# A change to a kernel

A Trainium2 kernel in raw Bass. Each change is traced through the code before it is run; then its result is given, and at the end why.

## The inputs

From the reference program:

~~~python
D_MODEL = 1024
BATCH = 1
SEQ = 256
DEPTH = 1
GRID_W = 64
CTX_LEN = 256
NH_M = 4
DQK_M = D_MODEL // 8
DV_M = D_MODEL // 4
MLSTM_CHUNK = 128
NH_D = 8
DH_D = D_MODEL // 16
Q_BLOCK = 128
ROPE_BASE = 10000.0
N_EXPERTS = 32
TOP_K = 4
D_FF = D_MODEL
SWIGLU_LIMIT = 7.0
SWIGLU_ALPHA = 1.702
EXPERT_BLOCK = 128
NORM_EPS = 1e-6
SPLIT_SIZES = (NH_M * DQK_M, NH_M * DQK_M, NH_M * DV_M, 4 * NH_M, NH_M * DV_M,
               NH_D * 2 * DH_D, NH_D * 2 * DH_D, NH_D * 2 * DH_D, D_MODEL, D_MODEL)
IN_COLS = sum(SPLIT_SIZES)
DEPTH_2 = 2
N_META = 16
BLOCK = 128
PAD = BLOCK - N_META
D_RNN = D_MODEL
LRU_BLOCKS = 8
LRU_BS = D_RNN // LRU_BLOCKS
LRU_C = 8.0
CONV_A = 4
N_Q_HEADS = 16
N_KV_HEADS = 2
HEAD_DIM = 64
Q_PER_KV = N_Q_HEADS // N_KV_HEADS
WINDOW = 128
Q_DIM = N_Q_HEADS * HEAD_DIM
KV_DIM = N_KV_HEADS * HEAD_DIM
EVEN_IN = 2 * D_RNN + Q_DIM + 2 * KV_DIM
EVEN_MIX = D_RNN + Q_DIM
D_SSM = 2 * D_MODEL
SSD_HEADDIM = 64
SSD_HEADS = D_SSM // SSD_HEADDIM
def setup_inputs(seed=0):
    out = dict(first_inputs(seed))
    for name, value in second_inputs(seed + 1).items():
        if name != "x":
            out[name + "_2"] = value
    return out
def setup_inputs(seed=0):
    import zlib
    import numpy as np
    out = dict(_drawn_inputs(seed))
    spreads = {}
    factors = {'mlstm_norm_g': 15.088,
     'diff_norm_g': 9.536,
     'router_b': 3.156,
     'exp_b1': 8.0,
     'exp_b2': 37.553,
     'l0_lru_b_a_2': 40.372,
     'l0_lru_b_x_2': 8.0,
     'l0_ffn_conv_b_2': 5.439,
     'l1_ssm_conv_b_2': 7.747,
     'l1_ffn_conv_b_2': 8.0,
     'norm2_g': 2.673}
    for name, (base, spread) in spreads.items():
        noise = np.random.default_rng([zlib.crc32(name.encode()), seed]).standard_normal(out[name].shape)
        drawn = base * np.exp(spread * noise) if base else spread * noise
        out[name] = jnp.asarray(drawn.astype(out[name].dtype))
    for name, factor in factors.items():
        out[name] = (out[name] * factor).astype(out[name].dtype)
    return out
~~~

## The kernel

This version passes the check below. Parts that the changes do not touch are left out, as marked.

~~~python
import math
from contextlib import ExitStack
import concourse.bass as bass
from concourse import mybir
import numpy as np
F32 = mybir.dt.float32
I32 = mybir.dt.int32
U32 = mybir.dt.uint32
ALU = mybir.AluOpType
ACT = mybir.ActivationFunctionType
AX_X = mybir.AxisListType.X
P = 128
D = 1024
KT = D // P
T = 256
TT = T // P
EPS = 1e-6
NH_M, DV_M = 4, 256
NH_D, DH_D = 8, 64
LAM_INIT = 0.8 - 0.6 * math.exp(-0.3 * 0)
GRID_W, ROPE_BASE = 64, 10000.0
NE, TOPK, FF = 32, 4, 1024
# ... lines 23 to 28 stand in the diff
SLOPES = [2.0 ** (-8.0 * (i + 1) / HEADS2) for i in range(HEADS2)]
FF2 = 2816
FT = FF2 // P
DS = 2 * D
# ... lines 33 to 37 left out
SEG = [0, 272, 416]
STRIP = 432
R = 6
UW = 2048
NL = 2
def layout(items):
    at, out = 0, {}
    for name, n in items:
        out[name] = (at, n)
        at += n
# ... lines 48 to 54 stand in the diff
    ("d_skip", ST), ("gnorm", ST), ("f1_pre", 8), ("f1_post", 8), ("f1_cw", 3 * 44), ("f1_cb", 44)])
CONST, NCONST = layout([
    ("ident", P), ("ones", P), ("before", P), ("perm", P), ("mask", 2 * 512), ("cos", T), ("sin", T),
    ("slot", SLOTS), ("iota", NE), ("slope", HEADS2), ("pen", 3 * L), ("causal", STRIP), ("eps", 1)])
PEN_OFF = -1.0e30
def constants():
    out = np.zeros((P, NCONST), np.float32)
    def put(name, value):
        at, n = CONST[name]
        out[:, at:at + n] = np.asarray(value, np.float32).reshape(-1, n)
# ... lines 65 to 77 left out
    row, col = t[0] // GRID_W, t[0] % GRID_W
# ... lines 79 to 103 left out
def columns(a):
    a = np.asarray(a, np.float32).reshape(-1, P)
    return a.T
def pack_params(i):
    out = np.zeros((P, NPARAM), np.float32)
    def put(name, value):
        at, n = PARAM[name]
        out[:, at:at + n] = np.asarray(value).reshape(-1, n)
    both = np.stack([i["c"][0], i["c_ctx"]])
    put("c", both.reshape(2, KT, P).transpose(2, 1, 0))
    put("ada_b", columns(i["ada_b"]))
    put("norm1_g", columns(i["norm1_g"]))
    put("norm2_g", columns(i["norm2_g"]))
    put("final_g", columns(i["final_norm_g"]))
    put("mnorm_g", columns(i["mlstm_norm_g"]))
    put("dnorm_g", columns(i["diff_norm_g"]))
    lam = np.zeros((P, 4), np.float32)
    lam[:DH_D] = i["diff_lambda"][0].T
# ... lines 122 to 129 stand in the diff
    put("lru_cb", columns(i["l0_lru_conv_b_2"]))
    put("lru_ba", columns(i["l0_lru_b_a_2"]))
    put("lru_bx", columns(i["l0_lru_b_x_2"]))
    put("lru_lam", columns(i["l0_lru_lambda_2"]))
    put("sinks", i["l0_attn_sinks_2"].reshape(2, 8).T)
    for n in (0, 1):
        put(f"f{n}_pre", columns(i[f"l{n}_ffn_pre_norm_2"]))
        put(f"f{n}_post", columns(i[f"l{n}_ffn_post_norm_2"]))
        put(f"f{n}_cw", columns(i[f"l{n}_ffn_conv_w_2"]).reshape(P, 3, 2, FT).transpose(0, 1, 3, 2))
# ... lines 139 to 160 left out
def lay_out(i):
# ... lines 162 to 170 left out
    out = {
        "xT": tokens(i["x"][0]), "ctxT": tokens(i["ctx"][0]), "metaT": tokens(i["meta_tokens_2"]),
        "params": pack_params(i), "consts": constants(),
        "w_ada": units(i["ada_w"][0]),
        "w_proj": np.concatenate([units(a) for a in (q, k, v, o, dq, dk, dv)]),
        "w_gates": gates.reshape(KT, P, 16).transpose(1, 0, 2),
# ... lines 177 to 184 stand in the diff
        "w_l1": units(w1[:, :3 * DS]),
        "w_dt": w1[:, 3 * DS:].reshape(KT, P, SH).transpose(1, 0, 2),
        "w_l1o": deep_units(i["l1_w_out_2"], 1),
    }
# ... lines 189 to 196 left out
class Chain:
    def __init__(self, eng, sem):
        self.eng, self.sem, self.n = eng, sem, 0
    def __call__(self, ins):
        ins.then_inc(self.sem, 1)
        self.n += 1
        self.eng.wait_ge(self.sem, self.n)
class LoopChain:
    def __init__(self, eng, sem, i, per):
        self.eng, self.sem, self.i, self.per, self.n = eng, sem, i, per, 0
    def __call__(self, ins):
        ins.then_inc(self.sem, 1)
        self.n += 1
        self.eng.wait_ge(self.sem, self.i * self.per + self.n)
    def end(self):
        assert self.n == self.per, self.n
class Count:
    def __init__(self):
        self.unit = self.tile = self.out = self.norm = 0
def program(nc, dram, out):
    with ExitStack() as ctx:
# ... lines 218 to 220 left out
        def sem(name):
            if name not in sems:
                sems[name] = ctx.enter_context(nc.semaphore(name))
            return sems[name]
        ring = sb("ring", [P, R, UW])
        par = sb("par", [P, NPARAM])
# ... lines 227 to 231 left out
        bank = ctx.enter_context(nc.psum_tensor("bank", [P, 8, 512], F32))
# ... lines 233 to 235 left out
        def take(*shape, at=None):
            n = int(np.prod(shape))
            a = Place.at if at is None else at
            if at is None:
                Place.at += n
            Place.top = max(Place.top, a + n)
            assert a + n <= ARENA, (a + n, ARENA)
            v = arena[:, a:a + n]
            if len(shape) == 2:
                v = v.rearrange("p (a b) -> p a b", a=shape[0])
            if len(shape) == 3:
                v = v.rearrange("p (a b c) -> p a b c", a=shape[0], b=shape[1])
            return v
# ... lines 249 to 254 left out
        ident, ones = cst("ident"), cst("ones")
# ... lines 256 to 258 left out
        MOE0 = len(stream)
        EU = 12
# ... lines 261 to 279 left out
                eng.wait_ge(sem("unit_used"), at.unit)
# ... lines 281 to 320 left out
                    mm.then_inc(sem("unit_used"), 1)
                    at.unit += 1
        NB_NORM = 5
        def norm_squares(act, src, dst, tiles=KT):
# ... lines 325 to 387 left out
        PA = take(2, 4, 512, at=work)
# ... lines 389 to 394 left out
        Place.at = 0
        u2T = take(KT, T)
        u2tok = take(TT, D)
        sq2 = take(KT, T)
# ... lines 399 to 422 stand in the diff
        Place.at = 0
        ub = take(KT, L)
        sqb = take(KT, L)
# ... lines 426 to 479 left out
        def _(sp):
            def fill(n, src, width):
                if n >= R:
                    sp.wait_ge(sem("unit_used"), n - R + 1)
                sp.dma_start(ring[:, n % R, 0:width], src).then_inc(sem(f"filled{n % R}"), 16)
            for n, (src, width) in enumerate(stream):
                fill(n, src, width)
            def fill_experts(i, e, filled, used, u0, used0):
# ... lines 488 to 494 stand in the diff
                fill_experts(e, e, "filled", "unit_used", MOE0, MOE0)
            sp.wait_ge(sem("most_known"), 1)
            most = sp.value_load(most_i[0:1, 0:1], min_val=0, max_val=T)
            sp.wait_ge(sem("unit_used"), TAIL0)
            with sp.If(most > SLOTS):
                sp.nop().then_inc(sem("more_used"), R)
# ... lines 501 to 511 left out
        def _(act):
            at = Count()
            chain = Chain(act, sem("act_chain"))
            act.dma_start(par[:, :], dram["params"]).then_inc(sem("par_loaded"), 16)
            act.dma_start(xT, dram["xT"]).then_inc(sem("x_loaded"), 16)
            act.dma_start(ctxT[:, :, :], dram["ctxT"]).then_inc(sem("x_loaded"), 16)
            act.dma_start(con[:, :], dram["consts"]).then_inc(sem("con_loaded"), 16)
            act.dma_start(wg[:, :, :], dram["w_gates"]).then_inc(sem("con_loaded"), 16)
            act.dma_start(wr[:, :, :], dram["w_router"]).then_inc(sem("con_loaded"), 16)
            act.dma_start(wdt[:, :, :], dram["w_dt"]).then_inc(sem("con_loaded"), 16)
            act.dma_start(hT[:, :, 0:META], dram["metaT"]).then_inc(sem("con_loaded"), 16)
# ... lines 523 to 537 left out
            def copy_tiles(n_units, dst, width, func=ACT.Copy, done=None, scale=1.0):
                for n in range(2 * n_units):
                    o, free = tile_out(act, at, n % 2 == 1)
                    act.activation(dst(n), o[:, 0:width], func, scale=scale).then_inc(free, 1)
            def copy_tokens(n_units, dst):
                for n in range(n_units):
                    for t in range(4):
                        o, free = tile_out(act, at, t == 3)
                        act.activation(dst[:, t, n * 256:(n + 1) * 256], o[:, 0:256], ACT.Copy).then_inc(free, 1)
# ... lines 547 to 555 left out
            act.activation(gt1[:, :, :], gt1[:, :, :], ACT.Exp, scale=-1.0).then_inc(sem("gate_exp"), 1)
            act.wait_ge(sem("gates_turned"), 1)
            for d in range(2):
                for kind in range(2):
                    ins = act.activation(grow[0:4, d, kind, :], bank[0:4, 2 * d + kind, :], ACT.Copy)
            ins.then_inc(sem("grow_ready"), 1)
            act.wait_ge(sem("acol_turned"), 1)
            act.activation(acol[:, :, :, :], bank[:, 4, 0:32].rearrange("p (a b c) -> p a b c", a=2, b=4),
                           ACT.Copy).then_inc(sem("acol_ready"), 1)
            def decay(i):
# ... lines 566 to 569 left out
                act.activation(emt[:, i % 2, :], bank[:, 2 + i % 2, T:2 * T], ACT.Exp).then_inc(sem("decay_ready"), 1)
# ... lines 571 to 579 left out
            act.activation(rs8[:, 0:4, :], bank[:, 0:2, :].rearrange("p a (b c) -> p (a b) c", c=T), ACT.Sqrt,
                           bias=cst("eps"), scale=1.0 / DV_M).then_inc(sem("a_root"), 1)
            phase(act, 2)
            act.wait_ge(sem("lam_sums"), 1)
            act.activation(lamc[:, 2:4], bank[:, 4, 0:2], ACT.Exp).then_inc(sem("lam_exp"), 1)
            for h in range(NH_D):
# ... lines 586 to 588 left out
                for j in range(4):
                    ins = act.activation(PA[:, h % 2, j, :], bank[:, j, :], ACT.Exp, bias=nm[:, h % 2, j:j + 1],
                                         scale=DH_D ** -0.5, accum_out=den[:, h % 2, j:j + 1])
                ins.then_inc(sem("probs"), 1)
# ... lines 593 to 600 left out
                act.activation(bout[:, h, :], bank[:, 6 + h % 2, 0:T], ACT.Copy).then_inc(sem("bout_ready"), 1)
# ... lines 602 to 605 left out
            act.activation(rs8[:, :, :], bank[:, 0:4, :].rearrange("p a (b c) -> p (a b) c", c=T), ACT.Sqrt,
                           bias=cst("eps"), scale=1.0 / (2 * DH_D)).then_inc(sem("b_root"), 1)
            phase(act, 4)
            for p in range(4):
                for branch in range(2):
                    for c in range(2):
                        o, free = tile_out(act, at, c == 1)
                        act.activation(sg[:, c, :], o[:, 0:T], ACT.Sigmoid).then_inc(free, 1)
# ... lines 614 to 620 left out
            for k in range(KT):
                act.wait_ge(sem("u2_scaled"), k + 1)
                act.activation(u2T[:, k, :], u2T[:, k, :], ACT.Identity, bias=mod[:, 24 + k, 0:1])\
                   .then_inc(sem("u2_ready"), 1)
            for t in range(TT):
                for b in range(2):
                    act.wait_ge(sem("u2_turned"), 2 * t + b + 1)
                    act.activation(u2tok[:, t, b * 512:(b + 1) * 512], bank[:, 2 * t + b, :], ACT.Copy)\
# ... lines 629 to 666 stand in the diff
            act.wait_ge(sem("x2_ready"), 1)
            norm_squares(act, lambda k: xT[:, k, :], lambda k: sq2[:, k, :])
            norm_root(act, at, rs2, T, D)
            phase(act, 9)
            at.unit = TAIL0
            def pre_norm():
                norm_squares(act, lambda k: hT[:, k, :], lambda k: sqb[:, k, :])
                norm_root(act, at, rsb, L, D)
            def result_tiles(parts):
                for k in range(KT):
# ... lines 677 to 680 left out
                    act.activation(ym[:, k, :], o[:, 0:L], ACT.Copy).then_inc(free, 1)
                norm_root(act, at, rsb, L, D)
            def ffn():
                pre_norm()
                for j in range(FT):
                    if j >= 2:
                        act.wait_ge(sem("ffn_conv"), at.ffn + j - 1)
                    for c in range(2):
                        o, free = tile_out(act, at, c == 1)
                        act.activation(up[:, j % 2, c, 2:], o[:, 0:L], ACT.Copy).then_inc(free, 1)
# ... lines 691 to 698 left out
            act.dma_start(wlru[:, :, :, :], dram["w_lru"]).then_inc(sem("lru_loaded"), 16)
            pre_norm()
            chain(act.activation(lru1[:, :], prm("lru_lam", 0, 8), ACT.Abs))
            act.activation(lru1[:, :], lru1[:, :], ACT.Exp, scale=-1.0).then_inc(sem("lam_exps"), 1)
# ... lines 703 to 705 left out
            for n in range(8):
                o, free = tile_out(act, at, n % 2 == 1)
                act.activation(xr[:, n, 3:], o[:, 0:L], ACT.Copy).then_inc(free, 1)
            for n in range(8):
                o, free = tile_out(act, at, n % 2 == 1)
                act.activation(q0[:, n, :], o[:, 0:L], ACT.Copy).then_inc(free, 1)
            o, free = tile_out(act, at, False)
            act.activation(k0, o[:, 0:L], ACT.Copy).then_inc(free, 1)
            o, free = tile_out(act, at, True)
            act.activation(v0[:, 0:2, :], o[:, 0:2 * P].rearrange("p (a b) -> p a b", a=2), ACT.Copy)
            act.activation(v0[0:META, 2, :], o[0:META, 2 * P:3 * P], ACT.Copy).then_inc(free, 1)
# ... lines 717 to 724 left out
            for n in range(8):
                act.activation(th[:, n, :], rg[:, n, :], ACT.Tanh, scale=lru2[:, n:n + 1]).then_inc(sem("lru_tanh"), 1)
            act.wait_ge(sem("lru_tanh"), 8)
            for n in range(8):
                act.activation(rg[:, n, :], rg[:, n, :], ACT.Exp, scale=nlru[:, n:n + 1]).then_inc(sem("lru_decay"), 1)
# ... lines 730 to 742 left out
            for i in range(HEADS2):
                act.wait_ge(sem("swa_negmax"), i + 1)
                b = i % 2
                for t, (t0, n) in enumerate(TOK):
                    act.activation(sc[0:n, b, t, 0:t0 + n], sc[0:n, b, t, 0:t0 + n], ACT.Exp, bias=snm[0:n, b, t:t + 1],
                                   scale=HD ** -0.5, accum_out=sden[0:n, b, t:t + 1])
# ... lines 749 to 814 left out
        def _(dve):
# ... lines 816 to 823 left out
            chain(dve.tensor_scalar(dg[:, :], prm("dnorm_g", 0, 8), 1.0 - LAM_INIT, None, ALU.mult))
# ... lines 825 to 835 left out
            for t in range(4):
                ins = dve.tensor_tensor(gtok[:, t, :], bank[:, 4, t * 16:(t + 1) * 16], prm("gate_b", 0, 16), ALU.add)
# ... lines 838 to 868 left out
            def decay_args(i):
                h, d = i // 2, i % 2
                dve.wait_ge(sem("m_rows"), i + 1)
                for c in range(4):
                    ins = dve.tensor_scalar(E2[:, i % 2, c, :], bank[:, 2 + i % 2, 0:T], acol[:, d, c, h:h + 1], 0.0,
                                            ALU.add, ALU.min)
                ins.then_inc(sem("arg_ready"), 1)
            def weights(i):
# ... lines 877 to 881 left out
                for b in range(2):
                    ins = dve.scalar_tensor_tensor(
# ... lines 884 to 886 left out
            def divide(i):
# ... lines 888 to 891 left out
                for j in range(2):
                    dst = aout[:, 2 * h + j, :] if d == 0 else tmp[:, j, :]
                    ins = dve.tensor_tensor(dst, bank[:, 4, j * T:(j + 1) * T], dinv, ALU.mult)
# ... lines 895 to 922 left out
            for j in range(2):
                ins = dve.tensor_tensor(lamc[:, j:j + 1], prm("lam_p", 2 * j), prm("lam_p", 2 * j + 1), ALU.mult)
            ins.then_inc(sem("lam_prod"), 1)
# ... lines 926 to 929 left out
            for h in range(NH_D):
                dve.wait_ge(sem("scores"), h + 1)
                for j in range(4):
                    ins = dve.reduce_max(mx[:, j:j + 1], bank[:, j, :], AX_X)
# ... lines 934 to 938 left out
                for qt in range(2):
                    chain(dve.tensor_scalar(PA[:, h % 2, qt, :], PA[:, h % 2, qt, :], rden[:, qt:qt + 1], None, ALU.mult))
                    dve.scalar_tensor_tensor(out=PA[:, h % 2, qt, :], in0=PA[:, h % 2, 2 + qt, :],
                                             scalar=rden[:, 2 + qt:3 + qt], in1=PA[:, h % 2, qt, :],
                                             op0=ALU.mult, op1=ALU.add).then_inc(sem("a_ready"), 1)
# ... lines 944 to 946 left out
            for k in range(KT):
                ins = dve.scalar_tensor_tensor(out=bout[:, k, :], in0=bout[:, k, :], scalar=dg[:, k:k + 1],
# ... lines 949 to 965 left out
            for k in range(8):
                o, free = tile_out(dve, at, k % 2 == 1)
                dve.scalar_tensor_tensor(out=xT[:, k, :], in0=o[:, 0:T], scalar=mod[:, 16 + k, 0:1], in1=xT[:, k, :],
                                         op0=ALU.mult, op1=ALU.add).then_inc(free, 1)
# ... lines 970 to 975 left out
            for t in range(TT):
                chain(dve.tensor_tensor(lg[:, t, :], bank[:, 4, t * NE:(t + 1) * NE], prm("router_b", 0, NE), ALU.add))
                chain(dve.max(top[:, t, :], lg[:, t, :]))
                chain(dve.max_index(topi[:, t, :], top[:, t, :], lg[:, t, :]))
                chain(dve.tensor_copy(topf[:, t, :], topi[:, t, :]))
                dve.tensor_scalar(ntop[:, t:t + 1], top[:, t, 0:1], -1.0, None, ALU.mult).then_inc(sem("top_negated"), 1)
                chain(dve.tensor_scalar(chosen[:, t, :], cst("iota"), topf[:, t, 0:1], None, ALU.is_equal))
                for j in range(1, TOPK):
                    ins = dve.scalar_tensor_tensor(out=chosen[:, t, :], in0=cst("iota"), scalar=topf[:, t, j:j + 1],
                                                   in1=chosen[:, t, :], op0=ALU.is_equal, op1=ALU.add)
# ... lines 986 to 1053 stand in the diff
            for k in range(KT):
                ins = dve.scalar_tensor_tensor(out=xT[:, k, :], in0=yacc[:, k, :], scalar=mod[:, 40 + k, 0:1],
                                               in1=xT[:, k, :], op0=ALU.mult, op1=ALU.add)
            ins.then_inc(sem("x2_ready"), 1)
# ... lines 1058 to 1073 left out
            def conv(dst, src, w, b, taps, last):
                chain(dve.tensor_scalar(dst, src[:, 0:L], w(0), b, ALU.mult, ALU.add))
                for k in range(1, taps):
                    ins = dve.scalar_tensor_tensor(out=dst, in0=src[:, k:k + L], scalar=w(k), in1=dst,
# ... lines 1078 to 1080 left out
                    else:
                        ins.then_inc(last, 1)
# ... lines 1083 to 1137 left out
            def swa_probs(i):
# ... lines 1139 to 1142 left out
                for t, (t0, n) in enumerate(TOK):
                    ins = dve.tensor_scalar(sc[0:n, b, t, 0:t0 + n], sc[0:n, b, t, 0:t0 + n], ssk[0:n, b, t:t + 1],
# ... lines 1145 to 1194 left out
            def ssm_args(h):
# ... lines 1196 to 1203 left out
                for c, (t0, n) in enumerate(TOK):
                    ins = dve.tensor_scalar(dec[0:n, h % 2, SEG[c]:SEG[c] + L - t0],
                                            bank[0:n, 2 + h % 2, SEG[c]:SEG[c] + L - t0],
                                            csc[0:n, c, h:h + 1], 0.0, ALU.add, ALU.min)
                ins.then_inc(sem("ssm_args"), 1)
            def ssm_weights(h):
# ... lines 1210 to 1213 left out
                for c, (t0, n) in enumerate(TOK):
                    seg = slice(SEG[c], SEG[c] + L - t0)
                    ins = dve.scalar_tensor_tensor(out=wts[0:n, h % 2, seg], in0=dec[0:n, h % 2, seg],
                                                   scalar=dtc[0:n, c, h:h + 1], in1=cbm[0:n, (h // 4) % 2, seg],
                                                   op0=ALU.mult, op1=ALU.mult)
                ins.then_inc(sem("ssm_weights"), 1)
# ... lines 1220 to 1247 left out
            at.unit += 2 * KT
            at.out += KT
            post_norm("f1_post")
            phase(dve, 20)
            for n in range(21, LAST_PHASE + 1):
                phase(dve, n)
        @block.gpsimd
# ... lines 1255 to 1261 stand in the diff
                phase(pool, n)
        @block.tensor
        def _(pe):
            at = Count()
# ... lines 1266 to 1294 left out
            mm.then_inc(sem("gates_turned"), 1)
# ... lines 1296 to 1403 left out
            pe.wait_ge(sem("norm_root"), 2)
            pe.matmul(bank[:, 5, 0:NE], cst("before"), chosen[:, 0, :], start=True, stop=True)
            pe.matmul(bank[:, 5, NE:2 * NE], cst("before"), chosen[:, 1, :], start=True, stop=False)
            pe.matmul(bank[:, 5, NE:2 * NE], ones, chosen[:, 0, :], start=False, stop=True)
# ... lines 1408 to 1470 stand in the diff
            at.unit = TAIL0
            norm_sums(pe, at, lambda k: sq2[:, k, :], T)
            phase(pe, 9)
# ... lines 1474 to 1501 left out
            mm.then_inc(sem("unit_used"), 1)
# ... lines 1503 to 1588 left out
            for h in range(SH):
# ... lines 1590 to 1595 left out
                for c, (t0, m) in enumerate(TOK):
                    mm = pe.matmul(bank[s:s + 64, 4 + n % 2, t0:L], xt[0:m, c, h * HD:(h + 1) * HD],
                                   wts[0:m, h % 2, SEG[c]:SEG[c] + L - t0], start=(c == 0), stop=(c == 2),
                                   skip_group_check=True)
# ... lines 1600 to 1622 left out
        chain(dve.scalar_tensor_tensor(out=q, in0=q, scalar=1.0 / n, in1=e, op0=ALU.add, op1=ALU.mult))
    chain(dve.scalar_tensor_tensor(out=q, in0=q, scalar=1.0, in1=s, op0=ALU.add, op1=ALU.mult))
    chain(dve.tensor_scalar(e, q, 2.0, None, ALU.mult))
def kernel(**inputs):
# ... lines 1627 to 1630 left out
    dram = {name: nc.dram_tensor(f"in_{name}", a.shape, F32, kind="ExternalInput").ap()
# ... lines 1632 to 1637 left out
~~~

## The check

Each version is built for the chip and then run in the instruction-level simulator with its race detector on. The run must end, and the outputs must be finite and agree with the reference within bounds. A version can fail by a data race, a semaphore race, a deadlock, NaN or inf, wrong values, a read of memory that it has not written, or a refusal by the build. The simulator fills memory that was never written with NaN and refuses most reads of bytes that still belong to an earlier tile.

## Change 1, to the kernel above

~~~diff
--- before.py
+++ after.py
@@ -23,6 +23,17 @@
 SLOTS = 96
 PASSES = -(-T // SLOTS)
 LIMIT, ALPHA = 7.0, 1.702
+GROUP = 32
+ROUNDS = [[(0, 0), (0, 1), (0, 2), (1, 0)], [(2, 0), (2, 1), (1, 1), (1, 2)], [(3, 0), (3, 1), (3, 2), (2, 2)]]
+def pieces(tasks):
+    out = []
+    for j, (b, g) in enumerate(tasks):
+        if out and out[-1][1] == b and out[-1][2] + out[-1][3] == g:
+            q, b0, g0, n = out.pop()
+            out.append((q, b0, g0, n + 1))
+        else:
+            out.append((j, b, g, 1))
+    return out
 META = 16
 L = META + T
 HEADS2, HD = 16, 64
@@ -48,7 +59,7 @@
     return out, at
 PARAM, NPARAM = layout([
     ("c", 2 * KT), ("ada_b", 48), ("norm1_g", 8), ("norm2_g", 8), ("final_g", 8), ("mnorm_g", 8),
-    ("dnorm_g", 8), ("lam_p", 4), ("gate_b", 16), ("router_b", NE), ("b1", NE * 16), ("b2", NE * 8),
+    ("dnorm_g", 8), ("lam_p", 4), ("gate_b", 16), ("router_b", NE), ("b1", NE * 16),
     ("l0_pre", 8), ("l0_post", 8), ("lru_cw", 32), ("lru_cb", 8), ("lru_ba", 8), ("lru_bx", 8),
     ("lru_lam", 8), ("sinks", HEADS2), ("f0_pre", 8), ("f0_post", 8), ("f0_cw", 3 * 44), ("f0_cb", 44),
     ("l1_pre", 8), ("l1_post", 8), ("ssm_cw", 4 * CT), ("ssm_cb", CT), ("dt_bias", 1), ("a_log", 1),
@@ -122,8 +133,7 @@
     put("lam_p", lam)
     put("gate_b", i["mlstm_gate_b"])
     put("router_b", i["router_b"])
-    put("b1", columns(i["exp_b1"]).reshape(P, NE, 2, 8).transpose(0, 1, 3, 2))
-    put("b2", columns(i["exp_b2"]))
+    put("b1", columns(i["exp_b1"]).reshape(P, NE, 2, 4, 2).transpose(0, 1, 3, 2, 4))
     put("l0_pre", columns(i["l0_mix_pre_norm_2"]))
     put("l0_post", columns(i["l0_mix_post_norm_2"]))
     put("lru_cw", columns(i["l0_lru_conv_w_2"]))
@@ -177,8 +187,9 @@
         "w_merge": np.stack(merge, axis=1).reshape(16, P, -1),
         "w_out": units(i["w_out"][0]),
         "w_router": i["router_w"][0].reshape(KT, P, NE).transpose(1, 0, 2),
-        "w_e1": i["exp_w1"][0].reshape(NE, KT, P, 2, 8, P).transpose(0, 4, 2, 1, 3, 5).reshape(NE, 8, P, -1),
-        "w_e2": i["exp_w2"][0].reshape(NE, KT, P, 4, 256).transpose(0, 3, 2, 1, 4).reshape(NE, 4, P, -1),
+        "w_e1": i["exp_w1"][0].reshape(NE, KT, P, 2, 4, 2 * P).transpose(0, 1, 2, 4, 3, 5).reshape(NE, KT, P, -1),
+        "w_e2": i["exp_w2"][0].reshape(NE, 4, 2, P, D).transpose(0, 1, 3, 2, 4).reshape(NE, 4, P, -1),
+        "b2rows": i["exp_b2"][0],
         "w_l0": units(w0),
         "w_lru": np.stack([i["l0_lru_w_a_2"], i["l0_lru_w_x_2"]]).transpose(2, 0, 1, 3),
         "w_l0o": deep_units(wo0, 1),
@@ -399,24 +410,25 @@
         yacc = take(KT, T)
         rs2 = take(T)
         xe = take(KT, SLOTS)
+        ht = take(3, 512)
+        hg = take(2, 2, P)
+        hl = take(2, 2, P)
+        sgm = take(2, 2, P)
         actT = take(KT, SLOTS)
-        yT = take(KT, SLOTS)
         ys = take(D)
         sel = take(TT, SLOTS)
         selg = take(TT, SLOTS)
         sgT = take(TT, P)
-        hg = take(2, SLOTS)
-        hl = take(2, SLOTS)
-        hp = take(2, SLOTS)
-        sgm = take(2, SLOTS)
+        b2r = take(D)
+        gateT = take(T)
         lg = take(TT, NE)
         top = take(TT, 8)
         topf = take(TT, 8)
         chosen = take(TT, NE)
         ntop = take(TT)
         gsum = take(TT)
-        gate = take(TT, NE + 1)
-        place = take(TT, NE + 1)
+        gate = take(TT, NE + 2)
+        place = take(TT, NE + 2)
         slots = take(SLOTS)
         topi = sb("topi", [P, TT, 8], U32)
         most_i = sb("most_i", [P, 1], I32)
@@ -488,7 +500,7 @@
                 for j in range(EU):
                     s = (u0 + j) % R
                     sp.wait_ge(sem(used), i * EU + (used0 + j - R + 1))
-                    name, c = ("w_e1", j) if j < 8 else ("w_e2", j - 8)
+                    name, c = ("w_e1", j) if j < KT else ("w_e2", j - KT)
                     sp.dma_start(ring[:, s, :], dram[name][bass.ds(e, 1), c, :, :].rearrange("a p n -> (a p) n"))\
                       .then_inc(sem(f"{filled}{s}"), 16)
             with sp.Fori(0, NE) as e:
@@ -629,38 +641,51 @@
                        .then_inc(sem("u2tok_ready"), 1)
             for t in range(TT):
                 act.wait_ge(sem("top_negated"), t + 1)
-                act.activation(gate[:, t, 0:NE], lg[:, t, :], ACT.Exp, bias=ntop[:, t:t + 1])\
+                act.activation(gate[:, t, 1:NE + 1], lg[:, t, :], ACT.Exp, bias=ntop[:, t:t + 1])\
                    .then_inc(sem("gate_exps"), 1)
+            act.wait_ge(sem("gate_turned"), 1)
+            act.activation(gateT[0:NE, :], bank[0:NE, 6, 0:T], ACT.Copy).then_inc(sem("gateT_ready"), 1)
             phase(act, 6)
-            def expert_act(i, e, used, u0, x):
-                act.wait_ge(sem(x + "sg_turned"), i + 1)
+            def gathered(n, x):
+                act.wait_ge(sem(x + "gathered"), n)
                 for b in range(2):
                     ins = act.activation(xe[:, 4 * b:4 * b + 4, :],
-                                         bank[:, b, 0:4 * SLOTS].rearrange("p (a b) -> p a b", a=4), ACT.Copy)
+                                         bank[:, 4 + b, 0:4 * SLOTS].rearrange("p (a b) -> p a b", a=4), ACT.Copy)
                 ins.then_inc(sem(x + "xe_ready"), 1)
-                act.activation(sgT[0:SLOTS, :, :], bank[0:SLOTS, 0:2, 512 - P:512], ACT.Copy)\
-                   .then_inc(sem(x + "sgT_ready"), 1)
-                for j in range(8):
-                    act.wait_ge(sem(x + "h_read"), i * 8 + (j + 1))
-                    act.activation(sgm[:, j % 2, :], hg[:, j % 2, :], ACT.Sigmoid, scale=ALPHA)\
+            def gates_turned(n, x):
+                act.wait_ge(sem(x + "sg_turned"), n)
+                act.activation(sgT[0:SLOTS, :, :], bank[0:SLOTS, 4, 0:T], ACT.Copy).then_inc(sem(x + "sgT_ready"), 1)
+            def expert_act(i, m, used, u0, x):
+                act.wait_ge(sem(used), i * EU + (u0 + KT))
+                for r in range(2):
+                    act.activation(ht[:, r, :], bank[:, r, :], ACT.Copy).then_inc(sem(x + "ht_ready"), 1)
+                gates_turned(m + 1, x)
+                for r in range(3):
+                    act.wait_ge(sem(x + "biased"), i * 3 + (r + 1))
+                    act.activation(sgm[:, r % 2, :, :], hg[:, r % 2, :, :], ACT.Sigmoid, scale=ALPHA)\
                        .then_inc(sem(x + "sig_ready"), 1)
-                for o in range(8):
-                    act.wait_ge(sem(used), i * EU + (u0 + 8 + (2 if o < 4 else 4)))
-                    act.activation(yT[:, o, :], bank[:, 4 + o // 4, (o % 4) * SLOTS:(o % 4 + 1) * SLOTS],
-                                   ACT.Identity, bias=par[:, bass.ds(e * 8 + (PARAM["b2"][0] + o), 1)])\
-                       .then_inc(sem(x + "y_ready"), 1)
-                for b in range(2):
-                    act.wait_ge(sem(x + "y_turned"), i * 2 + (b + 1))
-                    act.activation(ys[0:SLOTS, b * 512:(b + 1) * 512], bank[0:SLOTS, 6 + b, :], ACT.Copy)\
-                       .then_inc(sem(x + "ys_ready"), 1)
+                gathered(m + 2, x)
+                act.wait_ge(sem(used), i * EU + (u0 + EU))
+                for r, tasks in enumerate(ROUNDS):
+                    y = bank[:, 6 + r // 2, (r % 2) * 256:(r % 2 + 1) * 256]
+                    for q, b, g, n in pieces(tasks):
+                        for j, w in ((0, n),) if q == 0 and g == 0 else [(j, 1) for j in range(n)]:
+                            ins = act.activation(ys[(g + j) * GROUP:(g + j + w) * GROUP, b * 256:(b + 1) * 256],
+                                                 y[(q + j) * GROUP:(q + j + w) * GROUP, :], ACT.Copy)
+                ins.then_inc(sem(x + "ys_ready"), 1)
+            gathered(1, "")
             with act.Fori(0, NE) as e:
                 expert_act(e, e, "unit_used", MOE0, "")
+            gates_turned(NE + 1, "")
             phase(act, 7)
             most = act.value_load(most_i[0:1, 0:1], min_val=0, max_val=T)
             with act.If(most > SLOTS):
+                act.nop().then_inc(sem("more_ys_ready"), 1)
                 with act.Fori(0, PASSES - 1) as b:
+                    gathered(b * (NE + 1) + 1, "more_")
                     with act.Fori(0, NE) as e:
-                        expert_act(b * NE + e, e, "more_used", R, "more_")
+                        expert_act(b * NE + e, b * (NE + 1) + e, "more_used", R, "more_")
+                    gates_turned(b * (NE + 1) + (NE + 1), "more_")
             with act.Else():
                 act.nop()
             phase(act, 8)
@@ -986,68 +1011,95 @@
                     if j < TOPK - 1:
                         chain(ins)
                 ins.then_inc(sem("chosen_ready"), 1)
+            for c in (0, NE + 1):
+                chain(dve.memset(gate[:, :, c:c + 1], 0.0))
             for t in range(TT):
                 dve.wait_ge(sem("gate_exps"), t + 1)
                 dve.wait_ge(sem("chosen_ready"), t + 1)
-                chain(dve.tensor_tensor(gate[:, t, 0:NE], gate[:, t, 0:NE], chosen[:, t, :], ALU.mult))
-                chain(dve.reduce_sum(gsum[:, t:t + 1], gate[:, t, 0:NE], AX_X))
+                chain(dve.tensor_tensor(gate[:, t, 1:NE + 1], gate[:, t, 1:NE + 1], chosen[:, t, :], ALU.mult))
+                chain(dve.reduce_sum(gsum[:, t:t + 1], gate[:, t, 1:NE + 1], AX_X))
                 chain(dve.reciprocal(gsum[:, t:t + 1], gsum[:, t:t + 1]))
-                chain(dve.tensor_scalar(gate[:, t, 0:NE], gate[:, t, 0:NE], gsum[:, t:t + 1], None, ALU.mult))
+                dve.tensor_scalar(gate[:, t, 1:NE + 1], gate[:, t, 1:NE + 1], gsum[:, t:t + 1], None, ALU.mult)\
+                   .then_inc(sem("gate_ready"), 1)
+            dve.wait_ge(sem("gate_ready"), TT)
             chain(dve.memset(place[:, :, :], -1.0))
-            chain(dve.memset(gate[:, :, NE:NE + 1], 0.0))
             dve.wait_ge(sem("ranked"), 1)
             for t in range(TT):
-                chain(dve.scalar_tensor_tensor(out=place[:, t, 0:NE], in0=bank[:, 5, t * NE:(t + 1) * NE], scalar=1.0,
+                chain(dve.scalar_tensor_tensor(out=place[:, t, 1:NE + 1], in0=bank[:, 5, t * NE:(t + 1) * NE], scalar=1.0,
                                                in1=chosen[:, t, :], op0=ALU.add, op1=ALU.mult))
-                chain(dve.tensor_scalar(place[:, t, 0:NE], place[:, t, 0:NE], -1.0, None, ALU.add))
+                chain(dve.tensor_scalar(place[:, t, 1:NE + 1], place[:, t, 1:NE + 1], -1.0, None, ALU.add))
             chain(dve.reduce_max(gsum[:, 0:1], bank[:, 5, 2 * NE:3 * NE], AX_X))
             dve.tensor_copy(most_i[:, :], gsum[:, 0:1]).then_inc(sem("most_known"), 1)
             chain(dve.tensor_copy(slots[:, :], cst("slot")))
-            def select(e, chain):
+            for b in range(4):
+                dve.wait_ge(sem("b2_gated"), b + 1)
+                dve.tensor_copy(yacc[:, 2 * b:2 * b + 2, :], bank[:, b, :].rearrange("p (a b) -> p a b", a=2))
+            def select(c, n, x):
                 for t in range(TT):
-                    dve.tensor_scalar(sel[:, t, :], slots[:, :], place[:, t, bass.ds(e, 1)], None, ALU.is_equal)
-                    ins = dve.tensor_scalar(selg[:, t, :], slots[:, :], place[:, t, bass.ds(e, 1)],
-                                            gate[:, t, bass.ds(e, 1)], ALU.is_equal, ALU.mult)
-                return ins
-            def expert_dve(i, e, used, u0, x):
-                lc = LoopChain(dve, sem(x + "expert_chain"), i, 16)
-                for j in range(8):
-                    dve.wait_ge(sem(used), i * EU + (u0 + j + 1))
-                    h = bank[:, 2 + j % 2, :]
-                    col = PARAM["b1"][0] + 2 * j
-                    dve.tensor_scalar(hg[:, j % 2, :], h[:, 0:SLOTS], par[:, bass.ds(e * 16 + col, 1)], LIMIT,
-                                      ALU.add, ALU.min)
-                    dve.tensor_scalar(hl[:, j % 2, :], h[:, SLOTS:2 * SLOTS], par[:, bass.ds(e * 16 + (col + 1), 1)],
-                                      LIMIT, ALU.add, ALU.min).then_inc(sem(x + "h_read"), 1)
-                    dve.wait_ge(sem(x + "h_read"), i * 8 + (j + 1))
-                    lc(dve.tensor_scalar(hl[:, j % 2, :], hl[:, j % 2, :], -LIMIT, 1.0, ALU.max, ALU.add))
-                    lc(dve.tensor_tensor(hp[:, j % 2, :], hg[:, j % 2, :], hl[:, j % 2, :], ALU.mult))
-                    if j >= 1:
-                        dve.wait_ge(sem(x + "sig_ready"), i * 8 + j)
-                        dve.tensor_tensor(actT[:, j - 1, :], hp[:, (j - 1) % 2, :], sgm[:, (j - 1) % 2, :], ALU.mult)
-                dve.wait_ge(sem(x + "sig_ready"), i * 8 + 8)
-                dve.tensor_tensor(actT[:, 7, :], hp[:, 1, :], sgm[:, 1, :], ALU.mult).then_inc(sem(x + "act_ready"), 1)
+                    ins = dve.tensor_scalar(sel[:, t, :], slots[:, :], place[:, t, bass.ds(c, 1)], None, ALU.is_equal)
+                ins.then_inc(sem(x + "sel_ready"), 1)
+            def select_gates(c, n, x):
+                for t in range(TT):
+                    ins = dve.tensor_scalar(selg[:, t, :], slots[:, :], place[:, t, bass.ds(c, 1)],
+                                            gate[:, t, bass.ds(c, 1)], ALU.is_equal, ALU.mult)
+                ins.then_inc(sem(x + "selg_ready"), 1)
+            def accumulate(m, x):
+                for b, at_bank in enumerate((6, 7, 2, 3)):
+                    dve.wait_ge(sem(x + "scattered"), m * 4 + (b + 1))
+                    dve.tensor_tensor(yacc[:, 2 * b:2 * b + 2, :], yacc[:, 2 * b:2 * b + 2, :],
+                                      bank[:, at_bank, :].rearrange("p (a b) -> p a b", a=2), ALU.add)\
+                       .then_inc(sem(x + "acc_read"), 1)
+            def expert_dve(i, m, e, used, u0, x):
+                lc = LoopChain(dve, sem(x + "expert_chain"), i, 6)
+                select_gates(e, m, x)
+                dve.wait_ge(sem(x + "xe_ready"), m + 1)
+                select(e + 2, m, x)
+                dve.wait_ge(sem(used), i * EU + (u0 + KT))
+                dve.tensor_copy(ht[:, 2, :], bank[:, 2, :]).then_inc(sem(x + "ht2_ready"), 1)
+                def activate(r):
+                    dve.wait_ge(sem(x + "sig_ready"), i * 3 + (r + 1))
+                    for q, b, g, n in pieces(ROUNDS[r]):
+                        ins = dve.tensor_tensor(actT[:, 2 * b:2 * b + 2, g * GROUP:(g + n) * GROUP],
+                                                hl[:, r % 2, :, q * GROUP:(q + n) * GROUP],
+                                                sgm[:, r % 2, :, q * GROUP:(q + n) * GROUP], ALU.mult)
+                    ins.then_inc(sem(x + "act_ready"), 1)
+                for r, tasks in enumerate(ROUNDS):
+                    if r == 2:
+                        dve.wait_ge(sem(x + "act_ready"), i * 3 + 1)
+                    dve.wait_ge(sem(x + "h_turned"), i * 3 + (r + 1))
+                    h = bank[:, (3, 0, 1)[r], :]
+                    for q, b, g, n in pieces(tasks):
+                        for c in range(4):
+                            dst = (hg, hl)[c // 2][:, r % 2, c % 2, q * GROUP:(q + n) * GROUP]
+                            ins = dve.tensor_scalar(dst, h[:, c * P + q * GROUP:c * P + (q + n) * GROUP],
+                                                    par[:, bass.ds(e * 16 + (PARAM["b1"][0] + 4 * b + c), 1)], LIMIT,
+                                                    ALU.add, ALU.min)
+                    ins.then_inc(sem(x + "biased"), 1)
+                    dve.wait_ge(sem(x + "biased"), i * 3 + (r + 1))
+                    lc(dve.tensor_scalar(hl[:, r % 2, :, :], hl[:, r % 2, :, :], -LIMIT, 1.0, ALU.max, ALU.add))
+                    lc(dve.tensor_tensor(hl[:, r % 2, :, :], hl[:, r % 2, :, :], hg[:, r % 2, :, :], ALU.mult))
+                    if r >= 1:
+                        activate(r - 1)
+                activate(2)
                 lc.end()
-                dve.wait_ge(sem(x + "sg_turned"), i + 1)
-                select(e + 1, chain).then_inc(sem(x + "sel_ready"), 1)
-                for b in range(4):
-                    dve.wait_ge(sem(x + "scattered"), i * 4 + (b + 1))
-                    dve.tensor_tensor(yacc[:, 2 * b:2 * b + 2, :], yacc[:, 2 * b:2 * b + 2, :],
-                                      bank[:, b, :].rearrange("p (a b) -> p a b", a=2), ALU.add)\
-                       .then_inc(sem(x + "acc_read"), 1)
+                accumulate(m, x)
             phase(dve, 6)
-            select(0, chain).then_inc(sem("sel_ready"), 1)
+            select(1, 0, "")
             with dve.Fori(0, NE) as e:
-                expert_dve(e, e, "unit_used", MOE0, "")
+                expert_dve(e, e, e, "unit_used", MOE0, "")
+            select_gates(NE, NE, "")
+            accumulate(NE, "")
             phase(dve, 7)
             most = dve.value_load(most_i[0:1, 0:1], min_val=0, max_val=T)
             with dve.If(most > SLOTS):
                 with dve.Fori(0, PASSES - 1) as b:
                     dve.tensor_scalar(slots[:, :], slots[:, :], float(SLOTS), None, ALU.add).then_inc(sem("more_slots"), 1)
                     dve.wait_ge(sem("more_slots"), b + 1)
-                    select(0, chain).then_inc(sem("more_sel_ready"), 1)
+                    select(1, 0, "more_")
                     with dve.Fori(0, NE) as e:
-                        expert_dve(b * NE + e, e, "more_used", R, "more_")
+                        expert_dve(b * NE + e, b * (NE + 1) + e, e, "more_used", R, "more_")
+                    select_gates(NE, NE, "more_")
+                    accumulate(b * (NE + 1) + NE, "more_")
             with dve.Else():
                 dve.nop()
             phase(dve, 8)
@@ -1255,7 +1307,8 @@
         def _(pool):
             for n in range(1, 6):
                 phase(pool, n)
-            pool.memset(yacc[:, :, :], 0.0)
+            pool.memset(ys[:, :], 0.0).then_inc(sem("ys_ready"), 1)
+            pool.dma_start(b2r[0:NE, :], dram["b2rows"]).then_inc(sem("b2_loaded"), 16)
             for n in range(6, 8):
                 phase(pool, n)
             for n in range(8, LAST_PHASE + 1):
@@ -1408,63 +1461,96 @@
             pe.matmul(bank[:, 5, 2 * NE:3 * NE], ones, chosen[:, 0, :], start=True, stop=False)
             pe.matmul(bank[:, 5, 2 * NE:3 * NE], ones, chosen[:, 1, :], start=False, stop=True)\
               .then_inc(sem("ranked"), 1)
+            pe.wait_ge(sem("gate_ready"), TT)
+            for t in range(TT):
+                mm = pe.transpose(bank[0:NE, 6, t * P:(t + 1) * P], gate[:, t, 1:NE + 1], ident)
+            mm.then_inc(sem("gate_turned"), 1)
+            pe.wait_ge(sem("gateT_ready"), 1)
+            pe.wait_ge(sem("b2_loaded"), 16)
+            for o in range(KT):
+                mm = pe.matmul(bank[:, o // 2, (o % 2) * T:(o % 2 + 1) * T], b2r[0:NE, o * P:(o + 1) * P], gateT[0:NE, :],
+                               start=True, stop=True)
+                if o % 2 == 1:
+                    mm.then_inc(sem("b2_gated"), 1)
             phase(pe, 6)
-            def expert_pe(i, sel_n, filled, used, u0, x):
-                pe.wait_ge(sem(x + "sel_ready"), sel_n)
-                pe.wait_ge(sem(x + "acc_read"), i * 4)
+            def gather(n, x):
+                pe.wait_ge(sem(x + "sel_ready"), n)
                 for k in range(KT):
                     for t in range(TT):
-                        pe.matmul(bank[:, k // 4, (k % 4) * SLOTS:(k % 4 + 1) * SLOTS],
+                        mm = pe.matmul(bank[:, 4 + k // 4, (k % 4) * SLOTS:(k % 4 + 1) * SLOTS],
                                        u2tok[:, t, k * P:(k + 1) * P], sel[:, t, :], start=(t == 0), stop=(t == TT - 1))
+                mm.then_inc(sem(x + "gathered"), 1)
+            def turn_gates(n, x):
+                pe.wait_ge(sem(x + "selg_ready"), n)
                 for t in range(TT):
-                    mm = pe.transpose(bank[0:SLOTS, t, 512 - P:512], selg[:, t, :], ident)
+                    mm = pe.transpose(bank[0:SLOTS, 4, t * P:(t + 1) * P], selg[:, t, :], ident)
                 mm.then_inc(sem(x + "sg_turned"), 1)
-                pe.wait_ge(sem(x + "xe_ready"), i + 1)
+            def scatter(n_ys, n_sg, x, n_biased=None):
+                pe.wait_ge(sem(x + "ys_ready"), n_ys)
+                pe.wait_ge(sem(x + "sgT_ready"), n_sg)
+                for b, at_bank in enumerate((6, 7, 2, 3)):
+                    if at_bank == 3 and n_biased is not None:
+                        pe.wait_ge(sem(x + "biased"), n_biased)
+                    for c in range(2):
+                        o = 2 * b + c
+                        mm = pe.matmul(bank[:, at_bank, c * T:(c + 1) * T], ys[0:SLOTS, o * P:(o + 1) * P],
+                                       sgT[0:SLOTS, :, :], start=True, stop=True)
+                    mm.then_inc(sem(x + "scattered"), 1)
+            def expert_pe(i, m, filled, used, u0, x):
                 def unit(j):
                     n = u0 + j
                     s = n % R
                     pe.wait_ge(sem(f"{filled}{s}"), i * (16 * (EU // R)) + 16 * (n // R + 1))
                     return s
-                for j in range(8):
-                    s = unit(j)
-                    if j >= 2:
-                        pe.wait_ge(sem(x + "h_read"), i * 8 + (j - 1))
+                pe.wait_ge(sem(x + "xe_ready"), m + 1)
+                for k in range(KT):
+                    s = unit(k)
+                    for r, tasks in enumerate(ROUNDS):
+                        for q, (b, g) in enumerate(tasks):
+                            mm = pe.matmul(bank[q * GROUP:(q + 1) * GROUP, r, :], xe[:, k, g * GROUP:(g + 1) * GROUP],
+                                           ring[:, s, b * 512:(b + 1) * 512], start=(k == 0), stop=(k == KT - 1))
+                    mm.then_inc(sem(used), 1)
+                turn_gates(m + 1, x)
+                for r in range(3):
+                    if r == 2:
+                        pe.wait_ge(sem(x + "ht2_ready"), i + 1)
+                    else:
+                        pe.wait_ge(sem(x + "ht_ready"), i * 2 + (r + 1))
+                    for c in range(4):
+                        mm = pe.transpose(bank[:, (3, 0, 1)[r], c * P:(c + 1) * P], ht[:, r, c * P:(c + 1) * P], ident)
+                    mm.then_inc(sem(x + "h_turned"), 1)
+                scatter(i + 1, m + 1, x, i * 3 + 1)
+                gather(m + 2, x)
+                pe.wait_ge(sem(x + "act_ready"), i * 3 + 3)
+                pe.wait_ge(sem(x + "acc_read"), m * 4 + 2)
+                for j in range(4):
+                    s = unit(KT + j)
                     for c in range(2):
-                        for k in range(KT):
-                            mm = pe.matmul(bank[:, 2 + j % 2, c * SLOTS:(c + 1) * SLOTS],
-                                           ring[:, s, k * 256 + c * P:k * 256 + (c + 1) * P], xe[:, k, :],
-                                           start=(k == 0), stop=(k == KT - 1))
+                        k = 2 * j + c
+                        for r, tasks in enumerate(ROUNDS):
+                            for q, (b, g) in enumerate(tasks):
+                                mm = pe.matmul(bank[q * GROUP:(q + 1) * GROUP, 6 + r // 2, (r % 2) * 256:(r % 2 + 1) * 256],
+                                               actT[:, k, g * GROUP:(g + 1) * GROUP],
+                                               ring[:, s, c * D + b * 256:c * D + (b + 1) * 256],
+                                               start=(k == 0 and r != 1), stop=(k == KT - 1), skip_group_check=True)
                     mm.then_inc(sem(used), 1)
-                pe.wait_ge(sem(x + "act_ready"), i + 1)
-                for j in range(4):
-                    s = unit(8 + j)
-                    for c in range(2):
-                        o = 2 * j + c
-                        for k in range(KT):
-                            mm = pe.matmul(bank[:, 4 + o // 4, (o % 4) * SLOTS:(o % 4 + 1) * SLOTS],
-                                           ring[:, s, k * 256 + c * P:k * 256 + (c + 1) * P], actT[:, k, :],
-                                           start=(k == 0), stop=(k == KT - 1))
-                    mm.then_inc(sem(used), 1)
-                for o in range(8):
-                    pe.wait_ge(sem(x + "y_ready"), i * 8 + (o + 1))
-                    mm = pe.transpose(bank[0:SLOTS, 6 + o // 4, (o % 4) * P:(o % 4 + 1) * P], yT[:, o, :], ident)
-                    if o % 4 == 3:
-                        mm.then_inc(sem(x + "y_turned"), 1)
-                pe.wait_ge(sem(x + "ys_ready"), i * 2 + 2)
-                pe.wait_ge(sem(x + "sgT_ready"), i + 1)
-                for o in range(8):
-                    mm = pe.matmul(bank[:, o // 2, (o % 2) * T:(o % 2 + 1) * T], ys[0:SLOTS, o * P:(o + 1) * P],
-                                   sgT[0:SLOTS, :, :], start=True, stop=True)
-                    if o % 2 == 1:
-                        mm.then_inc(sem(x + "scattered"), 1)
+                pe.wait_ge(sem(x + "acc_read"), m * 4 + 4)
+            gather(1, "")
             with pe.Fori(0, NE) as e:
-                expert_pe(e, e + 1, "filled", "unit_used", MOE0, "")
+                expert_pe(e, e, "filled", "unit_used", MOE0, "")
+            turn_gates(NE + 1, "")
+            scatter(NE + 1, NE + 1, "")
             phase(pe, 7)
             most = pe.value_load(most_i[0:1, 0:1], min_val=0, max_val=T)
             with pe.If(most > SLOTS):
                 with pe.Fori(0, PASSES - 1) as b:
+                    m0 = b * (NE + 1)
+                    gather(m0 + 1, "more_")
                     with pe.Fori(0, NE) as e:
-                        expert_pe(b * NE + e, b * (NE + 1) + e + 1, "more_filled", "more_used", 0, "more_")
+                        expert_pe(b * NE + e, m0 + e, "more_filled", "more_used", 0, "more_")
+                    turn_gates(m0 + (NE + 1), "more_")
+                    scatter(b * NE + (NE + 1), m0 + (NE + 1), "more_")
+                    pe.wait_ge(sem("more_acc_read"), m0 * 4 + 4 * (NE + 1))
             with pe.Else():
                 pe.nop()
             phase(pe, 8)
~~~

### Trace

1. Hunks in order.
   - `GROUP`, `ROUNDS`, `pieces`: twelve (column block, slot group) tasks in three rounds of four 32-row tasks.
   - `PARAM` loses `b2`; `b1` is reordered.
   - `w_e1` and `w_e2` are relaid, still 8+4 units of 2048 columns; `b2rows` is new.
   - Arena: `ht`, `hg`, `hl`, `sgm`, `b2r`, `gateT` added or resized, `yT` and `hp` removed, `gate` and `place` widened to 34 columns.
   - SP: the unit name test uses `KT`.
   - ACT: `gateT`, `gathered`, `gates_turned`, `expert_act`; banks 0, 1, 4, 5, 6, 7.
   - DVE: gate columns shifted by one, `yacc` seeded from banks 0-3, `select`, `select_gates`, `accumulate`, `expert_dve`.
   - Pool: memset of `ys` with `ys_ready`, DMA of `b2r`.
   - PE: the b2 matmuls, `gather`, `turn_gates`, `scatter`, `expert_pe`, and code after the loops.

2. Layouts. `pieces` gives (0,0,0,3),(3,1,0,1); (0,2,0,2),(2,1,1,2); (0,3,0,3),(3,2,2,1). Each `w_e1` unit k holds, per block b, 256 gate then 256 linear columns, matching `ring[:, s, b * 512:(b + 1) * 512]`. The transposed chunk c of block b takes bias `e * 16 + 4 * b + c`, and the `b1` order is (b, half, c%2), so it agrees. `w_e2` unit j, half c holds row tile 2j+c, matching `actT[:, k]`. The ACT copies into `ys` are 64 or 96 rows only from partition 0 to 0, otherwise 32 rows at 0/32/64/96. These close.

3. Does the PSUM accumulation survive shared banks? In `expert_pe`, rounds 0 and 1 share bank 6 in column halves, with `start=(k == 0 and r != 1)`. At k=0, round 0 runs on all four quadrants first and clears their bits; round 1 then finds clear bits in columns 256-511 and overwrites. The Trainium skill's PSUM page gives exactly this idiom: the first-matmul flag only on the first group of a bank and quadrant, with disjoint columns. Round 2 starts bank 7 itself. The first-layer groups have a bank each and a quadrant each. Closed.

4. b2 seeding. ACT reads banks 0-3 for `u2tok` before it issues the `gateT` copy; PE writes banks 0-3 after `gateT_ready`. `b2r` is waited by `b2_loaded` 16. DVE fills `yacc` after `b2_gated` 1..4, each over one full bank. The sum of b2 times gate over all chosen experts is added once. `gate` columns 0 and 33 are zeroed, and `place` is -1 there. Every read of these has an earlier writer.

5. Space. The phase-6 arena items add to 16,396 floats, but `ARENA` is in lines left out, so no total can be compared.

6. First trip, i=m=e=0. DVE `select(1,0,"")` gives `sel_ready` 1; PE `gather(1)` writes banks 4 and 5; ACT copies `xe`, giving `xe_ready` 1. PE waits 1, then writes banks 0-2 and raises `used` eight times. `turn_gates(1)` writes bank 4 after that `xe_ready` wait, so ACT's reads of bank 4 are finished. ACT copies banks 0 and 1, DVE copies bank 2 under `ht2_ready`. Transposes go to banks 3, 0, 1; each overwritten bank has had its copy waited by `ht_ready` 1 or 2. Scatter takes `ys_ready` 1 from Pool; bank 2 is free by `ht2_ready`, bank 3 by `biased` 1. ACT's first `ys_ready` comes only after `used` reaches 12 above its base, which PE raises after this scatter, so no other increment can meet the wait.

7. Do the two-deep buffers race? At r=2 DVE overwrites `hg[:,0]` and `hl[:,0]` after `act_ready` 3i+1, raised by `activate(0)` at r=1, which itself waited `sig_ready` 3i+1. ACT rewrites `sgm[:,0]` only after `biased` 3i+3. `lc` is called twice a round, six in total, matching `LoopChain(..., i, 6)`. No cycle appears: PE needs only `biased` 3i+1 for its scatter.

8. Middle trip, i=5. PE waits `xe_ready` 6, `selg_ready` 6, `sgT_ready` 6 and `ys_ready` 6 (one from Pool plus five). `gather(7)` follows the `sgT_ready` 6 wait, so bank 4 is free; `sel_ready` 7 comes from one initial select plus six. `acc_read` 22 guards banks 6 and 7 for `w_e2`, and 24 guards banks 2 and 3. These match four increments per m.

9. Last trip, i=31, and the tail. PE `gather(33)` fills banks 4 and 5. ACT runs `gathered(m + 2, x)`, waiting `gathered` 33, and reads `bank[:, 4 + b, 0:4 * SLOTS]`, raising `xe_ready` to 33. In a loop trip, the next write of bank 4 stands behind `pe.wait_ge(sem(x + "xe_ready"), m + 1)`. After the loop PE goes straight to `turn_gates(NE + 1, "")`, whose only wait is `selg_ready` 33, and transposes into `bank[0:SLOTS, 4, t * P:(t + 1) * P]`, columns 0-255. Is that write ordered after ACT's read of columns 0-383 of bank 4?

10. Possible routes are followed.
   - `act_ready` 96, waited by PE, needs `sig_ready` 96; ACT raises that in its third sigmoid, which precedes the `gathered(33)` copies in program order.
   - `acc_read` 126 and 128 come from DVE, which waits on `scattered`, raised by PE.
   - `selg_ready` 33 comes from DVE's `select_gates(NE, NE, "")`; DVE's largest `xe_ready` wait is m+1 = 32.
   - The `filled` waits for the last units come from SP, which waits only for `used`.
   - `ys_ready` 33 would order it, since ACT raises it after the copies, but PE waits for it in `scatter`, after `turn_gates`.
   - `phase` 7 also comes later, and nothing printed in the loop joins the engines.

   So no wait joins ACT's final `xe` copy to PE's final transposes. PE has the four `w_e2` units in between, which makes an actual overlap unlikely in time, but issue timing is not an order. The skill's PSUM page says the chip does not arbitrate two engines in one bank and quadrant, and asks for a semaphore guard by bank.

11. The extra pass repeats the same shape with `turn_gates(m0 + (NE + 1), "more_")`. Its counts otherwise agree: 33 `gathered`, `xe_ready` and `selg_ready` per pass, with the final `more_acc_read` wait at 132 per pass.

12. One operand remains: the ACT copy into `sgT[0:SLOTS, :, :]` (96, 2, 128) from `bank[0:SLOTS, 4, 0:T]` (96, 256). Element counts agree at 256 per partition; whether the builder wants equal dimensions is not stated. The printed matmul already takes `sgT[0:SLOTS, :, :]` against a flat 256-column output, but that is another instruction, so this stays a small build risk.

13. Ranking. The arithmetic, the accumulation flags and the in-loop handshakes hold. The loop exit loses the `xe_ready` wait that each next trip supplied, leaving PE's write of bank 4 unordered with ACT's read on every schedule. The forecast is a data race on PSUM bank 4 after the last expert, with a shape refusal of the `sgT` copy as the lesser alternative.

Verdict before the run: it fails with a data race (chance of passing: 10 in 100).

### Result

The version failed with a data race.

~~~text
PsumBankConflict: PSUM bank conflict (core 0): PE WRITE(bank) and the earlier Activation READ(bank) both use PSUM bank 4, partitions 0-31, and nothing orders them: the earlier instruction is Activation instruction #726 and engine PE is only synchronized with Activation instructions through #725.
Prior Instruction I-1166 : ACT Activation wait:S[gathered]>=R[Activation_tmp_1163] out=[dt.float32@arena_set+8448:[[31744, 128], [1, 384]]] in=[dt.float32@bank_set+2048:[[4096, 128], [1, 384]], 0, 1, 0] func=ActivationFunctionType.Copy 
Current Instruction I-8402 :  PE Matmult wait:S[selg_ready]>=33 out=[dt.float32@bank_set+2048:[[4096, 96], [1, 128]]] in=[dt.float32@con_set:[[3441, 128], [1, 128]], dt.float32@arena_set+14272:[[31744, 128], [1, 96]]] start_tensor_calc=True stop_tensor_calc=True is_transpose=True tile_size=(128, 128) tile_position=(0, 0) 
~~~

## Trying a fix

Steps 9 and 10 found this fault: Activation #726 is the final `xe` copy's bank 4 half, I-8402 PE's transpose behind `selg_ready` 33, and #725 the last ordered Activation instruction. Step 11's extra pass has the same gap; both exits need the `xe_ready` wait.

~~~diff
--- before.py
+++ after.py
@@ -1539,4 +1539,5 @@
             with pe.Fori(0, NE) as e:
                 expert_pe(e, e, "filled", "unit_used", MOE0, "")
+            pe.wait_ge(sem("xe_ready"), NE + 1)
             turn_gates(NE + 1, "")
             scatter(NE + 1, NE + 1, "")
@@ -1549,4 +1550,5 @@
                     with pe.Fori(0, NE) as e:
                         expert_pe(b * NE + e, m0 + e, "more_filled", "more_used", 0, "more_")
+                    pe.wait_ge(sem("more_xe_ready"), m0 + (NE + 1))
                     turn_gates(m0 + (NE + 1), "more_")
                     scatter(b * NE + (NE + 1), m0 + (NE + 1), "more_")
~~~

ACT raises `xe_ready` once before the loop and 32 times in it, so 33 is reached exactly after both bank halves are read; each extra pass also adds 33. PE raised `gathered` 33 earlier, and ACT's last copy needs nothing later from PE, so no cycle arises. No space is added. The remaining risk is a second fault in the tail or the later phases, which the first stop hid. Chance of passing: 88 in 100.

The patched version passed the check.

The run confirms that the patched version builds, passes and orders PE's tail behind ACT's final copies; it was not run on a chip. The patch cures the fault. It gives up only the freedom to start the last gate transposes before both bank copies end. Whether the run entered the extra passes is not shown, so the `more_xe_ready` line rests on the code. By step 10, waiting for `ys_ready` 33 before `turn_gates` would also order that write, since ACT raises it after the copies, but it would also wait for the `ys` copies, which the transposes do not need.

## Why change 1 failed

The deciding rule is the one the Trainium skill gives on its PSUM page: guard by bank and quadrant, because the hardware does not arbitrate. Before the change nothing was gathered ahead: in each trip PE's `h` matmuls waited `xe_ready` `i + 1`, and the end of the loop left no `xe` copy outstanding.

An overlap would raise `PSUM_COLLISION`; whether one occurs on a chip was not tested. The copied `xe` feeds no later matmul of that pass, so a wrong read there would not by itself change the outputs; the error status would remain.

The trace in hindsight. The verdict before the run was right. Steps 9 and 10 decided it, by following routes from ACT to PE's last transposes and finding that each leaves ACT before the final `xe` copies.

Step 11 found the same shape in the extra passes, and the patched version adds the wait there too. Step 12's doubt over the `sgT` copy is settled: the build accepted it. Step 5 rested on the left-out `ARENA`; its layout fits the printed offsets 8448 for `xe` and 14272 for `selg`, and the message's row step 31744 is likely `ARENA`, well above 16,396.

To carry over. When a loop is pipelined so that each trip's first wait protects a buffer used at the end of the previous trip, check that the code after the loop has that wait, or another that orders the same accesses, before it reuses the buffer.
